# A change to a kernel

A Trainium2 kernel in raw Bass. Each change is traced through the code before it is run; then its result is given, and at the end why.

## The inputs

From the reference program:

~~~python
D_MODEL = 1024
BATCH = 1
SEQ = 256
DEPTH = 1
HEAD_DIM = 64
SB_HEADS = 8
DIL_GROUPS = ((128, 1), (512, 4), (2048, 16))
DIL_HEADS_PER_GROUP = 4
N_DIL_GROUPS = len(DIL_GROUPS)
DIL_HEADS = DIL_HEADS_PER_GROUP * N_DIL_GROUPS
SB_WIDTH = SB_HEADS * HEAD_DIM
DIL_WIDTH = DIL_HEADS * HEAD_DIM
DIL_OUT_WIDTH = DIL_HEADS_PER_GROUP * HEAD_DIM
IN_COLS = 3 * SB_WIDTH + 3 * DIL_WIDTH + 2 * D_MODEL
Q_BLOCK = 128
ROPE_THETA = 10000.0
PEER_HEADS = 8
PEER_NKEYS = 128
PEER_EXPERTS = PEER_NKEYS * PEER_NKEYS
PEER_QDIM = 256
PEER_HALF = PEER_QDIM // 2
PEER_TOPK = 16
PEER_TOKEN_CHUNK = 128
N_MOD = 6
EPS = 1e-6
PLE_DIM = 256
SGU_CHUNK = 128
SGU_GROUPS = 8
SGU_WIDTH = D_MODEL
SGU_GROUP_DIM = SGU_WIDTH // SGU_GROUPS
ATT_HEADS = 16
ATT_WIDTH = ATT_HEADS * HEAD_DIM
MOBA_BLOCK = 256
MOBA_TOPK = 3
Q_CHUNK = 64
REL_BUCKETS = 32
REL_MAX_DIST = 1024
D_FF = 4 * D_MODEL
SPLITS = (SGU_WIDTH, SGU_WIDTH, ATT_WIDTH, ATT_WIDTH, ATT_WIDTH, D_MODEL, D_MODEL)
def setup_inputs(seed=0):
    out = dict(first_inputs(seed))
    for name, value in second_inputs(seed + 1).items():
        if name != "x":
            out[name + "_2"] = value
    return out
def setup_inputs(seed=0):
    import zlib
    import numpy as np
    out = dict(_drawn_inputs(seed))
    spreads = {}
    factors = {'b_ada': 5.446,
     'g_mix': 8.0,
     'g_ffn': 6.124,
     'ln_v_g_2': 4.943,
     'ln_v_b_2': 8.0,
     'norm_ple_g_2': 26.278}
    for name, (base, spread) in spreads.items():
        noise = np.random.default_rng([zlib.crc32(name.encode()), seed]).standard_normal(out[name].shape)
        drawn = base * np.exp(spread * noise) if base else spread * noise
        out[name] = __import__('jax').numpy.asarray(drawn.astype(out[name].dtype))
    for name, factor in factors.items():
        out[name] = (out[name] * factor).astype(out[name].dtype)
    return out
~~~

## The kernel

This version passes the check below. Parts that the changes do not touch are left out, as marked.

~~~python
from contextlib import ExitStack
import numpy as np
import concourse.bass as bass
from concourse import mybir
F32 = mybir.dt.float32
U32 = mybir.dt.uint32
ALU = mybir.AluOpType
ACT = mybir.ActivationFunctionType
AX = mybir.AxisListType
P = 128
T, D = 256, 1024
TT, KC = T // P, D // P
HD = 64
SBW, DILW = 512, 768
SB_PAIRS = SBW // P
DIL_G, DIL_HP = 3, 2
DIL_RATE = (1, 4, 16)
DIL_WIN = (128, 512, 2048)
NH, NK, TOPK = 8, 128, 16
NU = TT * NH
DFF = 4096
AH = 16
NBUCK = 32
PLE = 256
EPS = 1e-6
SCALE = HD ** -0.5
# ... lines 27 to 36 stand in the diff
BANKS = ("M0", "M1", "SA", "S0", "S1", "T0", "T1", "OT")
VECTORS = ("g_mix", "g_ffn", "g_final", "norm_mix_g_2", "norm_ffn_g_2", "norm_ple_g_2", "norm_final_g_2")
STICKS = [(s, j) for lo in (0, 2) for s in ("sq", "sk") for j in (lo, lo + 1)]
FIRST = list(STICKS)
FIRST += [("sv", j) for j in range(SB_PAIRS)]
FIRST += [(s, x) for x in range(6) for s in ("dq", "dk")]
FIRST += [("dv", j) for j in range(6)]
FIRST += [(s, c) for c in range(KC) for s in ("ga", "gb")]
FIRST += [("br0", c) for c in range(KC)]
FIRST += [("out0", c) for c in range(KC)]
GUESTS = [("ldv", j) for j in range(4)] + [("q1", half) for half in (0, 1)]
FIRST += [("q0", half) for half in (0, 1)] + GUESTS
FIRST += [("lsv", j) for j in range(SB_PAIRS)]
FIRST += [("lga", 0), ("lgb", 0)]
GROUPS = [("v0", 4), ("v1", 4), ("bq0", 4), ("bk0", 4), ("bq1", 4), ("bk1", 4), ("va0", 4), ("va1", 4), ("u0", 4), ("u1", 4),
          ("ga0", 4), ("ga1", 4), ("gb0", 4), ("gb1", 4), ("plp", 2), ("wo0", 4), ("wo1", 4)]
GROUPS += [(f"ff1{g}", 4) for g in range(8)] + [("ff20", 16), ("ff21", 16), ("ple0", 4), ("ple1", 4)]
WINDOW = {name: w for w, (name, _) in enumerate(GROUPS)}
QUARTERS = sum(n for _, n in GROUPS)
LEAD = 8
def head_of(u):
    return u if u < NH else NU - 1 - u
SPREAD = 8
TURN_AT, turn_here = [], 0
for n in range(LEAD + QUARTERS):
    if turn_here > NH * TOPK or n % 16 == 15 and n // 16 < SPREAD:
        TURN_AT.append(None)
    else:
        TURN_AT.append(turn_here)
# ... lines 66 to 75 stand in the diff
def late_gates(phase):
    return [(("lga", "lgb")[n % 2], n // 2) for n in range(4 * (phase + 1), 4 * (phase + 2))]
SHARED = len(FIRST)
for phase in range(-1, NH - 1):
# ... lines 80 to 131 stand in the diff
class Steps:
    def __init__(self, sem):
        self.sem, self.n, self.reg, self.per, self.at = sem, 0, None, 0, 0
    def tick(self):
        self.n += 1
        return self.sem
    def now(self):
        return self.n if self.reg is None else self.reg * self.per + self.n
    def enter(self, reg, per):
        self.reg, self.per, self.at = reg, per, self.n
    def leave(self, bodies):
        assert self.n - self.at == self.per, (self.n - self.at, self.per)
        self.n, self.reg = self.at + bodies * self.per, None
def build(nc, A, K, out):
    with ExitStack() as ctx:
        def sb(name, shape, dt=F32):
            return ctx.enter_context(nc.sbuf_tensor(name, shape, dt))
        def sem(name):
            return ctx.enter_context(nc.semaphore(name))
        idents = sb("ident", [P, 4 * HALF])
        ident, swap, twice = idents[:, 0:P], idents[:, HALF:HALF + P], idents[:, P + HALF:P + 2 * HALF]
        ones = sb("ones", [P, P])
        eps_cols = sb("eps", [P, 2])
        eps, eps4 = eps_cols[:, 0:1], eps_cols[:, 1:2]
        xT = sb("xT", [P, KC, T])
# ... lines 157 to 162 left out
        ring = sb("ring", [P, RING, KC, P])
        NVEC = len(VECTORS) * KC
        vecT = sb("vecT", [P, NVEC + 6 * KC])
        col = {n: vecT[:, KC * i:KC * (i + 1)] for i, n in enumerate(VECTORS)}
# ... lines 167 to 174 left out
        keysT = sb("keysT", [P, 2 * NH, NK])
# ... lines 176 to 178 left out
        def carve(*shape, dt=F32):
            n = int(np.prod(shape))
# ... lines 181 to 183 left out
            if dt is not F32:
# ... lines 185 to 192 left out
        qs, ks = carve(SB_PAIRS, T), carve(SB_PAIRS, T)
        vs = carve(TT, SBW)
        at_dil = carved[0]
        roped = carve(DIL_G * DIL_HP, 2, T)
        vd = carve(TT, DILW)
        osb, odl = carve(SB_PAIRS, T), carve(DIL_HP, T)
# ... lines 199 to 203 left out
        dil_neg = carve(DIL_G * 384)
# ... lines 205 to 212 left out
        own_rows = carve(OWN, 2 * D)
# ... lines 214 to 244 left out
        row_slots = [own_rows[:, n, :] for n in range(OWN)]
        row_slots += [b[:, :, :].rearrange("p c t -> p (c t)") for b in (tmp, merged)]
        row_slots += [ring[:, n:n + 2, :, :].rearrange("p s c n -> p (s c n)") for n in range(0, VR, 2)]
        ada_slots = [arena[:, lo:lo + KC * 512].rearrange("p (b k) -> p b k", k=D)
                     for lo in (at_rows, at_rows + KC * 512, at_gate, at_dil)]
# ... lines 250 to 269 left out
        assert carved[0] <= at_attention, carved[0]
        carved[0] = at_attention
        rel1 = carve(AH, T)
        s1, p1 = carve(2, 1024), carve(2, 1024)
        y_b = qk_tok.rearrange("p a n -> p (a n)")
        ple = sgu_v, tmp[:, 4:8, :].rearrange("p a t -> p (a t)")
        o_tok = sgu_u
        k2T = xT
        z2 = merged[:, 0:2, :].rearrange("p a t -> p (a t)")
        sq2 = merged[:, 2:4, :].rearrange("p a t -> p (a t)")
        sguT = tmp[:, 0:4, :].rearrange("p a t -> p (a t)").rearrange("p (c t) -> p c t", t=P)
        pT = roots
        gt2_diag = sgu_u.rearrange("p (c t) -> p c t", t=P)
        products = sgu_v, v_att[:, 1, :]
        sgu_mask = z2[:, 0:P]
        ps = {b: None for b in BANKS}
        for b in ("M0", "M1", "SA"):
            ps[b] = ctx.enter_context(nc.psum_tensor(f"ps_{b}", [P, 512], F32))[:, :]
        wide = ctx.enter_context(nc.psum_tensor("ps_S", [P, 1024], F32))
        ps["S0"], ps["S1"] = wide[:, 0:512], wide[:, 512:1024]
        twin = ctx.enter_context(nc.psum_tensor("ps_T", [P, 1024], F32))
        ps["T0"], ps["T1"] = twin[:, 0:512], twin[:, 512:1024]
        ps["OT"] = ctx.enter_context(nc.psum_tensor("ps_OT", [P, 512], F32))[:, :]
        done = {b: sem(f"done_{b}") for b in BANKS}
        free = {b: sem(f"free_{b}") for b in BANKS}
# ... lines 295 to 301 stand in the diff
        ada_in = [sem(f"ada_in{s}") for s in range(2)]
        ada_used, mod_ready, c_in = sem("ada_used"), sem("mod_ready"), sem("c_in")
        setup_done, silu_half, silu_ready = sem("setup_done"), sem("silu_half"), sem("silu_ready")
        sq_ready, squared, squares_ready = sem("sq_ready"), sem("squared"), sem("squares_ready")
        scaled, h_norm1, h_norm2, h_high = sem("scaled"), sem("h_norm1"), sem("h_norm2"), sem("h_high")
        stick_z, stick_e, stick_ln, stick_sp, stick_d, stick_p = (
            sem(n) for n in ("stick_z", "stick_e", "stick_ln", "stick_sp", "stick_d", "stick_p"))
        roped_ready, swapped_in = sem("roped_ready"), [sem(f"swapped_in{n}") for n in range(2)]
        dil_max, dil_exp, dil_inv, dil_p = sem("dil_max"), sem("dil_exp"), sem("dil_inv"), sem("dil_p")
        merged_tile, x_out1 = sem("merged_tile"), sem("x_out1")
        gain_ready, first_sum, first_sqrt, shift_scored = (
            sem(n) for n in ("gain_ready", "first_sum", "first_sqrt", "shift_scored"))
        idx_ready, best_ready, gate_exp = sem("idx_ready"), sem("best_ready"), sem("gate_exp")
        rows_in = [sem(f"rows_in{s}") for s in range(ROW_SLOTS)]
        dotted, v_used, y_high = sem("dotted"), sem("v_used"), sem("y_high")
        act_arg, act_tanh, wgt_ready, diag_ready = sem("act_arg"), sem("act_tanh"), sem("wgt_ready"), sem("diag_ready")
        w_used = sem("w_used")
        tables_in, mask_in, sgu_ready = sem("tables_in"), sem("mask_in"), sem("sgu_ready")
        diag2_ready, vec_a_in, vec_b_in = sem("diag2_ready"), sem("vec_a_in"), sem("vec_b_in")
        x_sum, root_3, x_mid, root_4, r4_ready = (sem(n) for n in ("x_sum", "root_3", "x_mid", "root_4", "r4_ready"))
        gelu_sq, gelu_arg, gelu_th, gelu_done = (sem(n) for n in ("gelu_sq", "gelu_arg", "gelu_th", "gelu_done"))
        ln_mean, ln_root, v_normed = sem("ln_mean"), sem("ln_root"), sem("v_normed")
        soft_max, soft_exp, soft_inverse = sem("soft_max"), sem("soft_exp"), sem("soft_inverse")
        gate_th, gate_used, merged2 = sem("gate_th"), sem("gate_used"), sem("merged2")
        x_out2, x_ff2, root_6, r6_ready = sem("x_out2"), sem("x_ff2"), sem("root_6"), sem("r6_ready")
        ple_th, ple_used, x_ple, last_sq, r7_ready = (sem(n) for n in ("ple_th", "ple_used", "x_ple", "last_sq", "r7_ready"))
        sum_ready, root_7 = sem("sum_ready"), sem("root_7")
        o_gained, o_ready = sem("o_gained"), sem("o_ready")
        rel1_in = sem("rel1_in")
        out_done = sem("out_done")
        dve_step, act_step = sem("dve_step"), sem("act_step")
        def last_tanh(lo, hi):
            return z2 if hi <= 512 else sq2[:, lo - 512:hi - 512]
# ... lines 335 to 337 left out
        w_in_v = tile_view("w_in")
        w_ada_v = A["w_ada"].rearrange("b p k -> p b k")
        w_br_v, w_out_v, w_pq_v = tile_view("w_br"), tile_view("w_out"), tile_view("w_pq")
        w_second_v = tile_view("w_second")
# ... lines 342 to 356 left out
            return row_slots[ROW_SLOT[n][0]][:, D:2 * D]
        def landed_rows(n):
            return rows_in[ROW_SLOT[n][0]], 16 * ROW_SLOT[n][1]
        def row_taken(n):
            return v_used, n + 1
        def tile_tok(t):
            return slice(t * P, (t + 1) * P)
        def slots(lo, n):
            return ring[:, lo:lo + n] if lo < RING else guests[:, lo - RING:lo - RING + n]
        @block.tensor
        def _(pe):
            mm = nc.tensor.matmul
            projections = [0]
            def claim(bank, name):
                n = claims[bank]
                claims[bank] += 1
                use[name] = (bank, n)
                if n > 0:
                    pe.wait_ge(free[bank], n)
                return ps[bank]
            def claim_m(name):
                projections[0] += 1
                return claim(f"M{(projections[0] + 1) % 2}", name)
            def finish(m, name):
# ... lines 381 to 387 stand in the diff
                w = tile(name)
                for c in range(KC):
                    m = mm(bank[:, 0:T], w[:, c, :], hT[:, c, :], start=c == 0, stop=c == KC - 1)
                finish(m, name)
            def stick_part(i, c):
                name, b, lo = STICKS[i], ("M0", "M1", "T0", "T1")[i // 2], i % 2 * T
                if c == i % 2 == 0:
                    claims[b] += 1
                use[name] = (b, claims[b] - 1)
                w = tile(name)
                pe.wait_ge(h_norm1, c + 1)
                m = mm(ps[b][:, lo:lo + T], w[:, c, :], hT[:, c, :], start=i % 2 == c == 0, stop=i % 2 == 1 and c == KC - 1)
                if c == KC - 1 and i % 2 == 1:
                    finish(m, name)
            def values(name, tt, tiles):
                bank = claim_m(name)
                for t in tiles:
                    tile(t)
                lo, n = SLOT[tiles[0]][0], len(tiles)
                for c in range(KC):
                    m = mm(bank[:, 0:n * P], hT[:, c, tile_tok(tt)], slots(lo, n)[:, :, c, :],
                           start=c == 0, stop=c == KC - 1)
                finish(m, name)
            def head_rows(hh):
                return slice(HD * (hh % 2), HD * (hh % 2) + HD)
            def stick_scores0():
                for j in range(SB_PAIRS):
# ... lines 415 to 417 left out
                for j in range(SB_PAIRS):
                    for g in range(2):
                        r = head_rows(g)
                        m = mm(banks[g][:, j * P:(j + 1) * P], ks[r, j, 0:P], qs[r, j, 0:P], start=True, stop=True)
                        if j == SB_PAIRS - 1:
# ... lines 423 to 427 left out
            def stick_out0():
                bank = claim("OT", "stick0")
                pe.wait_ge(*emptied(("sv", 0)))
                for g in range(2):
                    r = head_rows(g)
                    pe.wait_ge(stick_p, g + 1)
                    for j in range(SB_PAIRS):
# ... lines 435 to 438 left out
            def stick_scores1(g):
                r = head_rows(g)
                for b, keys, name in (("S0", 0, "score1k0"), ("S1", 1, "score1k1")):
                    bank = claim(b, (name, g))
                    for j in range(SB_PAIRS):
# ... lines 444 to 451 left out
            def stick_out1(g):
# ... lines 453 to 457 left out
                for j in range(SB_PAIRS):
# ... lines 459 to 463 left out
            def pair(i, g):
                return DIL_G * i + g
            def dil_scores0(i, h):
                bank = claim(("SA", "S0")[h], ("dil0", i, h))
                pe.wait_ge(roped_ready, pair(i, DIL_G - 1) + 1)
                r = head_rows(h)
                for g in range(DIL_G):
                    x = pair(i, g)
                    m = mm(bank[:, g * P:(g + 1) * P], roped[r, x, 0, 0:P], roped[r, x, 1, 0:P], start=True, stop=True)
                finish(m, ("dil0", i, h))
            def dil_turn0(i, h):
                bank = claim(f"T{h}", ("turn0", i, h))
                pe.wait_ge(dil_p, 2 * i + h + 1)
                for g in range(DIL_G):
                    m = nc.tensor.transpose(bank[:, g * P:(g + 1) * P], sd[:, h, g * P:(g + 1) * P], ident[:, :])
                finish(m, ("turn0", i, h))
            def dil_out0(i):
                bank = claim("OT", ("dilo0", i))
                pe.wait_ge(*emptied(("dvB", 0)))
                for h in range(2):
                    r = head_rows(h)
                    pe.wait_ge(*emptied(("turn0", i, h)))
                    for g in range(DIL_G):
                        at = (2 * g + i) * P + h * HD
                        m = mm(bank[r, 0:P], vd[:, 0, at:at + HD], pt[:, h, g * P:(g + 1) * P],
                               start=g == 0, stop=g == DIL_G - 1)
                finish(m, ("dilo0", i))
            def dil_scores1(i, h):
                low, high = claim("S0", ("dil1a", i, h)), claim("S1", ("dil1b", i, h))
                r = head_rows(h)
                for g in range(DIL_G):
                    x = pair(i, g)
# ... lines 496 to 499 left out
            def dil_turn1(i, h):
                pe.wait_ge(dil_p, 4 + 2 * i + h + 1)
                for part, b in enumerate(("SA", "S0")):
# ... lines 503 to 507 left out
            def dil_out1(i):
# ... lines 509 to 511 left out
                for h in range(2):
# ... lines 513 to 515 left out
                    for g in range(DIL_G):
# ... lines 517 to 565 left out
            def query(u, half):
                t, h = divmod(u, NH)
                name = (f"q{u}", half)
                bank = claim_m(name) if u < NH + 2 else claim("SA", name)
                w = tile(name)
                for c in range(KC):
                    if u in (1, NH) and half == 0:
# ... lines 573 to 575 left out
            def scores(u):
                bank = claim("OT", ("sub", u))
                for half in range(2):
                    pe.wait_ge(*emptied((f"q{u}", half)))
                    m = mm(bank[:, half * NK:(half + 1) * NK], qT[:, 2 * (u % 2) + half, :],
                           keysT[:, 2 * head_of(u) + half, :], start=True, stop=True)
# ... lines 582 to 594 left out
            def accumulate(n):
                t, at = divmod(n, NH * TOPK)
                first, last = at == 0, at == NH * TOPK - 1
# ... lines 598 to 649 left out
            values(("sv", 0), 0, [("sv", j) for j in range(SB_PAIRS)])
            both_tiles(("dq", 0))
            stick_sums0(0)
            stick_sums0(1)
            both_tiles(("dk", 0))
            stick_out0()
            both_tiles(("dq", 1))
            both_tiles(("dk", 1))
            both_tiles(("dq", 2))
            both_tiles(("dk", 2))
            both_tiles(("dq", 3))
            both_tiles(("dk", 3))
            both_tiles(("dq", 4))
            both_tiles(("dk", 4))
# ... lines 664 to 666 left out
            both_tiles(("dq", 5))
            both_tiles(("dk", 5))
            four, two = [("dv", n) for n in range(4)], [("dv", n) for n in (4, 5)]
            values(("dvA", 0), 0, four)
            dil_turn0(0, 0)
            values(("dvB", 0), 0, two)
            dil_turn0(0, 1)
            values(("dvB", 1), 1, two)
            dil_out0(0)
            for c in range(KC):
                tile_gate(0, ("ga", c))
                tile_gate(0, ("gb", c))
# ... lines 679 to 706 left out
            values(("ldvA", 1), 1, [("ldv", j) for j in range(4)])
# ... lines 708 to 712 left out
            values(("lsvA", 1), 1, [("lsv", j) for j in (0, 1)])
            values(("lsvB", 1), 1, [("lsv", j) for j in (2, 3)])
            def beside(phase, k):
# ... lines 716 to 755 left out
                if phase < 3 and k in (1, 4, 9, 12):
                    tile_gate(1, late_gates(phase)[(1, 4, 9, 12).index(k)])
                if phase + 3 < NU:
# ... lines 759 to 762 left out
            for n in range(NH * TOPK):
# ... lines 764 to 769 left out
            def turn(t, name, sources):
                bank = claim(turned(t, turns[0]), name)
                turns[0] += 1
                for n, src in enumerate(sources):
                    m = nc.tensor.transpose(bank[:, n * P:(n + 1) * P], src, ident[:, :])
# ... lines 775 to 789 left out
            def last_half(number):
                for name, lo, hi in LAST[1][1:]:
                    bank = claim_m((name, 1))
                    for q in range(4):
                        w = tile(("w1", number + q)).rearrange("p c n -> p (c n)").rearrange("p (c n) -> p c n", n=512)
                        for c in range(2):
                            m = mm(bank[:, 0:hi - lo], h_b[:, 2 * q + c, :], w[:, c, lo - 512:hi - 512],
# ... lines 797 to 815 left out
            def second_out(t, a):
# ... lines 817 to 824 left out
                for g in range(2):
                    for jj in range(2):
                        i, h = 2 * g + jj, 2 * jj + g
                        at = a * 256 + h * HD
                        for keys in range(t + 1):
                            n = i * (t + 1) + keys
                            for lo in (0, HALF):
                                m = mm(bank[lo:lo + HALF, h * HD:(h + 1) * HD], p[:, n * P + lo:n * P + lo + HALF],
# ... lines 833 to 883 left out
            def second_block(t, step):
# ... lines 885 to 896 left out
                for w, (name, count) in enumerate(GROUPS):
# ... lines 898 to 903 left out
                    for q in range(count):
                        if name == "plp":
                            if t == 1:
                                number += 1
                                pieces(t, w, q)
                                continue
# ... lines 910 to 928 left out
            places = iter(range(LEAD + QUARTERS))
            def gather_step():
                turn_here = TURN_AT[next(places)]
                if turn_here is None:
                    return
                n = NH * TOPK + turn_here
                if turn_here < NH * TOPK:
                    beside(n // TOPK - 1, n % TOPK)
                for r in due(n):
                    accumulate(r)
            def no_step():
                pass
            second_block(0, gather_step)
            second_block(1, no_step)
        def last_use(name):
            what, n = name
            if what == "q7":
                return ("q8", n)
            if what == "sv":
                return ("sv", 0)
            if what == "lsv":
                return ("lsvA" if n < 2 else "lsvB", 1)
            if what == "dv":
                return ("dvA", 0) if n < 4 else ("dvB", 1)
            if what == "ldv":
                return ("ldvA", 1)
            return name
        @block.sync
        def _(eng):
            eng.dma_start(vecT[:, :], K["vecT"]).then_inc(vec_in, 16)
            eng.dma_start(xT[:, :, :].rearrange("p c t -> p (c t)"), A["x"]).then_inc(x_in, 16)
            eng.dma_start(silu_row, A["c"].partition_broadcast(P)).then_inc(c_in, 16)
# ... lines 961 to 983 stand in the diff
                    if name in GUESTS:
                        eng.wait_ge(ada_used, 16 + 4 * (7 if slot - RING < 4 else 8))
                    else:
# ... lines 987 to 994 stand in the diff
                    eng.wait_ge(*row_taken(landings[OWN + LENT + slot // 2][-1]))
                elif held is None:
                    return
                elif held[0] in ("w0", "w1") and isinstance(quarter_done[held], int):
                    eng.wait_ge(w_used, quarter_done[held])
                elif held[0] in ("w0", "w1"):
                    eng.wait_ge(*produced(quarter_done[held]))
                else:
                    eng.wait_ge(*produced(last_use(held)))
            def first_blocks(c):
                for s in range(2):
                    eng.dma_start(ada_slots[c // 2][:, 2 * (c % 2) + s, :], w_ada_v[:, KC * s + c, :]).then_inc(first_in[s][c], 16)
            first_blocks(0)
            first_tiles(0, 4)
            first_blocks(1)
            first_blocks(2)
            first_tiles(4, 8)
            for c in range(3, KC):
                first_blocks(c)
            first_tiles(8, 12)
            for dst, n in ((tri, "tri"), (stick_neg, "stick_neg")):
                eng.dma_start(dst, K[n]).then_inc(const_in, 16)
            for dst, n in ((cosT, "cos"), (sinT, "sin"), (dil_neg, "dil_neg"), (iota, "iota")):
                eng.dma_start(dst, K[n]).then_inc(const2_in, 16)
            eng.dma_start(idents[:, :], K["ident"]).then_inc(ident_in, 16)
            eng.dma_start(keysT[:, :, :].rearrange("p a b -> p (a b)"), A["peer_keys"]).then_inc(key_in, 16)
            first_tiles(12, FIRST.index(("q9", 0)))
            eng.wait_ge(*produced(("out1", KC - 1)))
            eng.wait_ge(*row_block_there(1, KC - 1))
            eng.dma_start(sgu_mask, K["sgu_mask"]).then_inc(mask_in, 16)
            eng.dma_start(sguT.rearrange("p a b -> p (a b)"), A["w_sgu_spatial_2"]).then_inc(mask_in, 16)
            eng.dma_start(pT[:, :, :].rearrange("p a b -> p (a b)"), A["p_2"]).then_inc(tables_in, 16)
            eng.dma_start(rel0.rearrange("p a b -> p (a b)"), A["rel0"]).then_inc(tables_in, 16)
            eng.dma_start(bsT, A["b_sgu_spatial_2"]).then_inc(tables_in, 16)
            eng.dma_start(vec_a, A["g_final"].partition_broadcast(P)).then_inc(vec_a_in, 16)
            eng.dma_start(vec_b, A["ln_v_g_2"].partition_broadcast(P)).then_inc(vec_b_in, 16)
            first_tiles(FIRST.index(("q9", 0)), ALONE + 4)
            eng.wait_ge(v_used, NU * TOPK)
            eng.dma_start(rel1.rearrange("p a b -> p (a b)"), A["rel1"]).then_inc(rel1_in, 16)
            first_tiles(ALONE + 4, len(FIRST))
            eng.wait_ge(o_ready, 2)
            eng.dma_start(out[0, tile_tok(1), 512:1024], o_tok[:, 512:1024]).then_inc(out_done, 16)
        @block.gpsimd
        def _(pool):
            nc.gpsimd.memset(ones[:, :], 1.0).then_inc(setup_done, 1)
# ... lines 1040 to 1046 stand in the diff
                pool.wait_ge(ada_used, 4 * (ch - 3) if ch < 6 else 16 + 4 * (ch - 5))
                pool.dma_start(ada_slots[ch % 2], w_ada_v[:, 4 * ch:4 * ch + 4, :]).then_inc(ada_in[ch % 2], 16)
            def gather(n):
                u, k = divmod(n, TOPK)
                s, _, held = ROW_SLOT[n]
                if s == OWN and held is None:
                    pool.wait_ge(h_norm2, KC // 2)
                    pool.wait_ge(h_high, KC // 2)
                elif held is not None:
                    pool.wait_ge(*row_taken(held))
                elif s < OWN:
                    for name in GUESTS[2 * s:2 * s + 2]:
                        pool.wait_ge(*produced(last_use(name)))
                elif s >= OWN + LENT:
                    for slot in (2 * (s - OWN - LENT), 2 * (s - OWN - LENT) + 1):
                        name = [name for name in FIRST[:SHARED] if SLOT[name][0] == slot][-1]
                        pool.wait_ge(*produced(last_use(name)))
                pool.indirect_dma_start(row_slots[s], None, A["peer_uv"],
                                        bass.IndirectOffsetOnAxis(ap=expert[:, u % 3, k:k + 1], axis=0))\
                    .then_inc(rows_in[s], 16)
            for u in range(NU):
                pool.wait_ge(idx_ready, u + 1 if u == 0 else u + 3)
                for k in range(TOPK):
                    if u == 0 and k in (1, 8):
                        pool.wait_ge(idx_ready, 2 if k == 1 else 3)
                    gather(u * TOPK + k)
        @block.scalar
        def _(act):
# ... lines 1075 to 1079 left out
            def own():
                act.wait_ge(st.sem, st.now())
# ... lines 1082 to 1152 left out
            def diagonal(n):
                u, k = divmod(n, TOPK)
# ... lines 1155 to 1182 left out
            def dil_raw(x):
                if x > 1:
                    act.wait_ge(roped_ready, x - 1)
                copy(("dq", x), raw[:, x % 2, 0, :])
                copy(("dk", x), raw[:, x % 2, 1, :])
                act.wait_ge(*emptied(("dq", x)))
                act.wait_ge(*emptied(("dk", x)))
                for lo in range(0, P, HD // 2):
                    to = lo + HD // 2 if lo % HD == 0 else lo - HD // 2
                    act.dma_start(swapped[to:to + HD // 2, x % 2], raw[lo:lo + HD // 2, x % 2]).then_inc(swapped_in[x % 2], 16)
# ... lines 1193 to 1214 left out
            for c in range(KC):
                for s, name in enumerate((("ga", c), ("gb", c))):
# ... lines 1217 to 1259 left out
            def beside(phase, k):
# ... lines 1261 to 1324 left out
                if phase < 3 and k in (2, 5, 10, 13):
                    name = late_gates(phase)[(2, 5, 10, 13).index(k)]
                    gate_tile(1, ("lga", "lgb").index(name[0]), name[1], name)
                if phase + 3 < NU:
# ... lines 1329 to 1332 left out
            def gather_turn(n):
                if n < NU * TOPK:
                    beside(n // TOPK - 1, n % TOPK)
                    if n % TOPK == 12 and n // TOPK + 1 < NU:
# ... lines 1337 to 1341 left out
            for n in range(NH * TOPK):
                gather_turn(n)
            def square_sum(t, src, junk, at, done_after=None):
                m = F(junk, src, ACT.Square, accum_out=col2[:, at:at + 1])
                return m
            def root(src, dst, signal, bias):
                F(col2[:, dst:dst + 1], col2[:, src:src + 1], ACT.Sqrt, bias=bias, scale=1.0 / D).then_inc(signal, 1)
# ... lines 1349 to 1392 left out
            def taken(t, w, q):
                at = (w, q)
                if q == 0 and w in (1, 2, 9, 10):
                    n = (1, 2, 9, 10).index(w)
                    gelu_take(("v0", "v1", "u0", "u1")[n], t, n)
                elif q == 2 and w in (1, 2, 9, 10):
                    gelu_tanh2(t, (1, 2, 9, 10).index(w))
# ... lines 1400 to 1505 left out
            def ple_tanh(t, part):
                name, lo, hi = LAST[t][part]
                act.wait_ge(r6_ready, t + 1)
                act.wait_ge(*produced((name, t)))
                F(last_tanh(lo, hi), ps[use[(name, t)][0]][:, 0:hi - lo], ACT.Tanh, scale=col2[:, R6H:R6H + 1])\
# ... lines 1511 to 1513 left out
            def last_squares(t, part):
                _, lo, hi = LAST[t][part]
                act.wait_ge(x_ple, 2 * t + part + 1)
                square_sum(t, x_tok[:, t, lo:hi], v_att[:, 1, lo:hi], X7_SQ + part).then_inc(last_sq, 1)
            def second_block(t, step):
# ... lines 1519 to 1531 left out
                for w, (name, count) in enumerate(GROUPS):
# ... lines 1533 to 1555 left out
            places = iter(range(LEAD + QUARTERS))
            def gather_step():
                turn_here = TURN_AT[next(places)]
                if turn_here is not None:
                    gather_turn(NH * TOPK + turn_here)
# ... lines 1561 to 1565 left out
        def _(dve):
            st = Steps(dve_step)
            V = nc.vector
            def own():
                dve.wait_ge(st.sem, st.now())
            def mod_dot(slot, at, b, weight):
                w = ada_slots[slot][:, at, :]
# ... lines 1573 to 1622 left out
            def turn_pair(x):
                if x > 0:
                    dve.wait_ge(roped_ready, x)
                for s in range(2):
                    dve.wait_ge(*emptied((("dq", "dk")[s], x)))
# ... lines 1628 to 1641 left out
            def dil_mask1(i, h):
                for part, (name, lo, hi) in enumerate((("dil1a", 0, 512), ("dil1b", 512, 768))):
                    dve.wait_ge(*produced((name, i, h)))
                    V.scalar_tensor_tensor(sd[:, h, lo:hi], ps[f"S{part}"][:, 0:hi - lo], SCALE,
                                           dil_neg[:, 384 + lo:384 + hi], ALU.mult, ALU.add)\
# ... lines 1647 to 1653 left out
            def merge(t, c):
# ... lines 1655 to 1658 left out
                dve.wait_ge(*emptied((("gb", "lgb")[t], c)))
# ... lines 1660 to 1699 left out
            def top8(vals, idx, src):
                own()
                V.max(vals[:, 0:8], src).then_inc(st.tick(), 1)
                own()
                V.max_index(idx[:, 0:8], vals[:, 0:8], src).then_inc(st.tick(), 1)
            def next8(vals, idx, src, work):
                V.match_replace(work, vals[:, 0:8], src, LOWEST).then_inc(st.tick(), 1)
# ... lines 1707 to 1710 left out
            def top16(vals, idx, src, work):
                top8(vals, idx, src)
                next8(vals, idx, src, work)
# ... lines 1714 to 1733 left out
            def route_index(u, lo=0, hi=TOPK):
                n, ks = hi - lo, slice(lo, hi)
                own()
                if hi == TOPK:
# ... lines 1738 to 1768 left out
            def dot(n):
                u, k = divmod(n, TOPK)
                if n % (NH * TOPK) == 0:
                    for half in range(2):
                        dve.wait_ge(*emptied(("rows", u // NH, half)))
                dve.wait_ge(*landed_rows(n))
                V.scalar_tensor_tensor(up_row(n), up_row(n), 1.0, h_rows[u // NH], ALU.mult, ALU.mult,
# ... lines 1776 to 1876 left out
            def beside(phase, k):
# ... lines 1878 to 1914 left out
                if phase == NH - 2 and k in (12, 15):
                    route_half(NH + 1, k // 15)
                u = phase + 2
                if u < NU:
                    if k in (1, 3) and u != NH + 1:
# ... lines 1920 to 1924 left out
            def gather_turn(n):
                if n % 2 == 0 and n > 0:
                    weigh(n - 1)
                if n < NU * TOPK:
                    beside(n // TOPK - 1, n % TOPK)
                if n < NU * TOPK:
                    if n % TOPK == 14 and n // TOPK + 1 < NU:
# ... lines 1932 to 2084 left out
            def ple_add(t, part):
                _, lo, hi = LAST[t][part]
                th, xs = last_tanh(lo, hi), x_tok[:, t, lo:hi]
                dve.wait_ge(ple_th, 2 * t + part + 1)
                dve.wait_ge(*emptied((f"plp{lo // 512}", t)))
                V.scalar_tensor_tensor(th, th, 1.0, ple[t][:, lo:hi], ALU.add, ALU.mult).then_inc(st.tick(), 1)
# ... lines 2091 to 2100 left out
            def added(t, w, q):
                at = (w, q)
                if w in (1, 2, 9, 10) and q in (1, 3):
                    n = (1, 2, 9, 10).index(w)
# ... lines 2105 to 2167 left out
            def second_block(t, step):
# ... lines 2169 to 2184 left out
                for w, (name, count) in enumerate(GROUPS):
# ... lines 2186 to 2191 left out
                for part in range(1, len(LAST[t])):
                    ple_add(t, part)
                    if part == len(LAST[t]) - 1:
                        _, lo, hi = LAST[t][part]
                        dve.wait_ge(x_ple, 2 * t + part + 1)
                        V.scalar_tensor_tensor(v_att[:, 1, lo:hi], x_tok[:, t, lo:hi], 1.0, x_tok[:, t, lo:hi], ALU.mult, ALU.mult,
# ... lines 2198 to 2207 left out
            for n in range(NH * TOPK):
                gather_turn(n)
            places = iter(range(LEAD + QUARTERS))
            def gather_step():
                turn_here = TURN_AT[next(places)]
                if turn_here is not None:
                    gather_turn(NH * TOPK + turn_here)
# ... lines 2215 to 2218 left out
def shape_constants():
    f = np.float32
    p, t = np.arange(P), np.arange(T)
    half = HD // 2
    inv = (f(10000.0) ** (-np.arange(half, dtype=f) / f(half))).astype(f)
    ang = (t.astype(f)[:, None] * inv[None, :]).astype(f)
    K = {"ident": np.eye(P, dtype=f)[:, np.r_[0:P, 0:HALF, 0:HALF]], "tri": (p[:, None] >= p[None, :]).astype(f),
         "cos": np.cos(ang).astype(f).T[p % half], "sin": np.sin(ang).astype(f).T[p % half]}
    K["ident"][:, P + HALF:] += np.eye(P, dtype=f)[:, HALF:]
    K["sin"] *= np.where(p % HD < half, -1, 1).astype(f)[:, None]
    before = np.where(p[:, None] < p[None, :], 0, NEG)
    K["stick_neg"] = before.astype(f)
    dist0, dist1 = p[:, None] - p[None, :], P + p[:, None] - t[None, :]
    ok = [[(d >= 0) & (d <= w) & (d % r == 0) for w, r in zip(DIL_WIN, DIL_RATE)] for d in (dist0, dist1)]
    K["dil_neg"] = np.concatenate([np.where(m, 0, NEG) for part in ok for m in part], 1).astype(f)
    K["sgu_mask"] = (p[:, None] <= p[None, :]).astype(f)
    K["iota"] = np.broadcast_to(np.arange(TOPK), (P, TOPK)).astype(f)
    return {n: np.ascontiguousarray(a) for n, a in K.items()}
def rel_index():
    d = (P + np.arange(P))[:, None] - np.arange(T)[None, :]
    n = np.maximum(d, 0)
    f = np.float32
    exact = NBUCK // 2
    large = exact + (np.log(np.maximum(n, exact).astype(f) / f(exact)) / f(np.log(1024 / exact)) * f(exact)).astype(np.int32)
    bucket = np.where(n < exact, n, np.minimum(large, NBUCK - 1))
    return np.where(d >= 0, bucket, NBUCK)
def column_tiles(w, width=P):
    k, n = w.shape
    return w.reshape(k // P, P, n // width, width).transpose(2, 1, 0, 3).reshape(n // width, P, k // P * width)
# ... lines 2248 to 2253 stand in the diff
    vec = np.concatenate(vectors, 0).T
    for name in VECTORS[:-1]:
        if name != "g_final":
            x.pop(name)
    x["norm_final_g_2"] = x["norm_final_g_2"].reshape(D)
    x["x"] = x["x"][0].reshape(T, KC, P).transpose(2, 1, 0).reshape(P, KC * T)
    x["peer_uv"] = np.concatenate([x.pop("peer_u")[0], x.pop("peer_v")[0]], 1)
    x["p_2"] = x["p_2"][0, 0].reshape(T, 2, P).transpose(2, 1, 0).reshape(P, 2 * T)
    x["peer_keys"] = x["peer_keys"][0].transpose(3, 0, 1, 2).reshape(P, 2 * NH * NK)
    x["w_sgu_spatial_2"] = x["w_sgu_spatial_2"][0].transpose(2, 0, 1).reshape(P, KC * P)
    table = np.concatenate([x.pop("rel_bias_2"), np.full((1, AH), NEG, np.float32)], 0)
    rel = table[rel_index()].transpose(0, 2, 1)
    x["rel0"] = rel[:, :, P:].reshape(P, AH * P)
    x["rel1"] = rel.reshape(P, AH * T)
# ... lines 2268 to 2285 stand in the diff
    from concourse.bass_utils import run_bass_kernel_spmd as run
    nc = bacc.Bacc("TRN2", target_bir_lowering=False, num_devices=1)
    arrays, A, K = {}, {}, {}
    laid, vec = lay_out(inputs)
    for name, value in laid.items():
        arrays[f"in_{name}"] = np.ascontiguousarray(value)
        A[name] = nc.dram_tensor(f"in_{name}", arrays[f"in_{name}"].shape, F32, kind="ExternalInput").ap()
    constants = shape_constants()
    constants["vecT"] = vec
    for name, value in constants.items():
        arrays[f"const_{name}"] = np.ascontiguousarray(value)
        K[name] = nc.dram_tensor(f"const_{name}", value.shape, F32, kind="ExternalInput").ap()
    out = nc.dram_tensor("out", (1, T, D), F32, kind="ExternalOutput").ap()
    build(nc, A, K, out)
    r = run(nc, [arrays], core_ids=[0])
    return r.results[0]["out"]
~~~

## The check

Each version is built for the chip and then run in the instruction-level simulator with its race detector on. The run must end, and the outputs must be finite and agree with the reference within bounds. A version can fail by a data race, a semaphore race, a deadlock, NaN or inf, wrong values, a read of memory that it has not written, or a refusal by the build. The simulator fills memory that was never written with NaN and refuses most reads of bytes that still belong to an earlier tile.

## Change 1, to the kernel above

~~~diff
--- before.py
+++ after.py
@@ -27,10 +27,10 @@
 GELU_A, GELU_C = 0.044715, float(np.sqrt(2.0 / np.pi))
 NEG = -1e30
 LOWEST = -3.0e38
-RING, OPENING = 13, 12
-OWN, LENT, VR = 3, 2, 8
+RING = 12
+OWN, LENT, VR = 3, 2, 6
 ROW_SLOTS = OWN + LENT + VR // 2
-EARLY = 62
+EARLY = 63
 LAG = 2
 ARENA = 28272
 SECOND_END = 18254
@@ -66,10 +66,10 @@
         turn_here += 1
 def due(n):
     return [n - LAG] if LAG <= n < NU * TOPK else list(range(n - LAG, n)) if n == NU * TOPK else []
-OPENERS, CYCLES = (4, 6, 0, 1, 3, 2, 7, 8), ((4, 6, 0, 1, 3, 2, 7, 8, 5), (6, 0, 1, 2, 7, 8, 5))
+OPENERS, CYCLES = (4, 6, 0, 1, 3, 2, 7), ((4, 6, 0, 1, 3, 2, 7, 5), (6, 0, 1, 2, 7, 5))
 ROW_SLOT, landings = [], {s: [] for s in range(ROW_SLOTS)}
 for n in range(NU * TOPK):
-    s = (OPENERS + 6 * CYCLES[0])[n] if n < EARLY else CYCLES[1][(n - EARLY) % 7]
+    s = (OPENERS + 7 * CYCLES[0])[n] if n < EARLY else CYCLES[1][(n - EARLY) % len(CYCLES[1])]
     ROW_SLOT.append((s, len(landings[s]) + 1, landings[s][-1] if landings[s] else None))
     landings[s].append(n)
 HALF = P // 2
@@ -80,52 +80,53 @@
     u = phase + 3
     if phase in (3, 4):
         what = "br1" if phase == 3 else "out1"
-        FIRST += [(what, c) for c in range(3)] + [(f"q{u}", 0), (what, 3), (f"q{u}", 1)] + [(what, c) for c in range(4, KC)]
+        FIRST += [(what, c) for c in range(4)] + [(f"q{u}", 0), (f"q{u}", 1)] + [(what, c) for c in range(4, KC)]
     elif phase < 3:
         FIRST += late_gates(phase)[2 if phase < 0 else 0:2] + [(f"q{u}", 0), (f"q{u}", 1)] + late_gates(phase)[2:]
     else:
         FIRST += [(f"q{u}", 0), (f"q{u}", 1)]
 TURNS = 0
-for n in range(LEAD + QUARTERS):
+for n in range(0, LEAD + QUARTERS, 2):
+    turns_here = [t for t in TURN_AT[n:n + 2] if t is not None]
+    for t in turns_here:
+        if t // TOPK + NH + 2 < NU and t % TOPK == 5:
+            FIRST += [(f"q{t // TOPK + NH + 2}", half) for half in (0, 1)]
     if n >= LEAD:
-        FIRST.append(("w0", n - LEAD))
-    if TURN_AT[n] is not None:
-        if TURNS // TOPK + NH + 2 < NU and TURNS % TOPK in (5, 7):
-            FIRST.append((f"q{TURNS // TOPK + NH + 2}", TURNS % TOPK // 7))
-        TURNS += 1
+        FIRST += [("w0", n - LEAD), ("w0", n - LEAD + 1)]
+    TURNS += len(turns_here)
 assert TURNS == NH * TOPK + 1
 ALONE = len(FIRST)
 PLP = range(sum(n for _, n in GROUPS[:WINDOW["plp"]]), sum(n for _, n in GROUPS[:WINDOW["plp"] + 1]))
 FIRST += [("w1", n) for n in range(QUARTERS) if n not in PLP]
 LATE = ALONE - 12
+PAIRS = RING // 2
 KEPT = {("q8", half): ("q7", half) for half in (0, 1)}
 SLOT, BEFORE = {}, {}
-loads, held = [0] * (RING + len(GUESTS)), [None] * RING
-order = list(range(OPENING))
-for n, name in enumerate(FIRST):
+loads, held = [0] * (PAIRS + len(GUESTS) // 2), [None] * PAIRS
+order = list(range(PAIRS))
+for n in range(0, len(FIRST), 2):
+    pair = FIRST[n:n + 2]
     if n == SHARED:
-        order = [RING - 1] + list(range(VR, RING - 1))
+        order = [4, 5, 3]
     elif n == LATE:
-        by_last_row = sorted(range(VR // 2), key=lambda s: landings[OWN + LENT + s][-1])
-        order = [2 * s + i for s in by_last_row for i in (0, 1)] + order
-    if name in KEPT:
-        SLOT[name] = SLOT[KEPT[name]]
-        order.append(SLOT[name][0])
-        continue
-    if name in GUESTS:
-        s = RING + GUESTS.index(name)
-        loads[s] += 1
-        SLOT[name] = (s, 16)
-        continue
-    if name == ("lga", 0):
-        order = [0, 1]
-    s = order.pop(0)
-    if name not in KEPT.values():
-        order.append(s)
-    loads[s] += 1
-    SLOT[name] = (s, 16 * loads[s])
-    BEFORE[name] = held[s]
-    held[s] = name
+        order = sorted(range(VR // 2), key=lambda s: landings[OWN + LENT + s][-1]) + order
+    if pair[0] in KEPT:
+        p = SLOT[KEPT[pair[0]]][0] // 2
+        order.append(p)
+    elif pair[0] in GUESTS:
+        p = PAIRS + GUESTS.index(pair[0]) // 2
+        loads[p] += 1
+    else:
+        if pair[0] == ("lga", 0):
+            order = [0]
+        p = order.pop(0)
+        if pair[0] not in KEPT.values():
+            order.append(p)
+        loads[p] += 1
+        BEFORE[pair[0]] = held[p]
+        held[p] = pair[1]
+    for i, name in enumerate(pair):
+        SLOT[name] = (2 * p + i, 16 * loads[p])
 (X3_SQ, X3_ROOT, R3, X4_SQ, X4_ROOT, R4, R4H, LN_PART, _, LN_SUM, LN_NEG, LN_SQ, LN_ROOT, LN_INV, X5_SQ, _, X5_SUM, R5,
  X6_SQ, _, X6_SUM, X6_ROOT, R6, R6H, X7_SQ, _, _, X7_SUM, X7_ROOT, R7) = range(30)
 LAST = ((("ple0", 0, 512), ("ple1", 512, 1024)), (("ple0", 0, 512), ("ple1", 512, 768), ("ple1b", 768, 1024)))
@@ -295,7 +296,7 @@
         claims = {b: 0 for b in BANKS}
         use = {}
         quarter_done = {}
-        tile_in = [sem(f"tile_in{s}") for s in range(RING + len(GUESTS))]
+        tile_in = [sem(f"tile_in{s}") for s in range(PAIRS + len(GUESTS) // 2)]
         vec_in, ident_in, x_in, key_in, const_in, const2_in = (
             sem(n) for n in ("vec_in", "ident_in", "x_in", "key_in", "const_in", "const2_in"))
         first_in = [[sem(f"first_in{s}_{c}") for c in range(KC)] for s in range(2)]
@@ -381,7 +382,10 @@
                 m.then_inc(done[use[name][0]], 1)
             def tile(name):
                 slot, landed = SLOT[name]
-                pe.wait_ge(tile_in[slot], landed)
+                pe.wait_ge(tile_in[slot // 2], landed)
+                if name[0] in ("br0", "br1"):
+                    both = slots(slot // 2 * 2, 2).rearrange("p s c n -> p (s c n)")
+                    return both[:, slot % 2 * 6 * P:(slot % 2 + 1) * 6 * P].rearrange("p (c n) -> p c n", n=P)
                 return slots(slot, 1)[:, 0]
             def both_tiles(name):
                 bank = claim_m(name)
@@ -961,23 +965,22 @@
             def source(name):
                 what, n = name
                 if what in ("sq", "sk", "sv", "lsv"):
-                    return w_in_v[:, ("q", "k", "v").index(what[-1]) * SB_PAIRS + n, :]
-                if what in ("dq", "dk"):
-                    i, g = divmod(n, DIL_G)
-                    return w_in_v[:, 12 + 6 * ("dq", "dk").index(what) + 2 * g + i, :]
+                    return w_in_v[:, 2 * ("q", "k", "v").index(what[-1]) + n // 2, :]
+                if what == "dq":
+                    return w_in_v[:, 6 + n, :]
                 if what in ("dv", "ldv"):
-                    return w_in_v[:, 24 + n, :]
-                if what[-2:] in ("ga", "gb"):
-                    return w_in_v[:, 30 + KC * ("ga", "gb").index(what[-2:]) + n, :]
+                    return w_in_v[:, 12 + n // 2, :]
+                if what in ("ga", "lga"):
+                    return w_in_v[:, 15 + n, :]
                 if what in ("br0", "br1"):
-                    return w_br_v[:, n, :]
+                    return w_br_v[:, n // 2, :]
                 if what in ("out0", "out1"):
-                    return w_out_v[:, n, :]
+                    return w_out_v[:, n // 2, :]
                 if what in ("w0", "w1"):
-                    return w_second_v[:, n, :]
-                return w_pq_v[:, 2 * head_of(int(what[1:])) + n, :]
+                    return w_second_v[:, n // 2, :]
+                return w_pq_v[:, head_of(int(what[1:])), :]
             def first_tiles(lo, hi):
-                for name in FIRST[lo:hi]:
+                for name in FIRST[lo:hi:2]:
                     if name in KEPT:
                         continue
                     slot, _ = SLOT[name]
@@ -987,8 +990,8 @@
                         free_slot(name, slot)
                     src = source(name)
                     n = src.shape[1]
-                    to = slots(slot, 1).rearrange("p s c n -> p (s c n)")[:, 0:n]
-                    eng.dma_start(to, src).then_inc(tile_in[slot], 16)
+                    to = slots(slot, 2).rearrange("p s c n -> p (s c n)")[:, 0:n]
+                    eng.dma_start(to, src).then_inc(tile_in[slot // 2], 16)
             def free_slot(name, slot):
                 held = BEFORE[name]
                 if name[0] in ("w0", "w1") and slot < VR and held[0] not in ("w0", "w1"):
@@ -1040,7 +1043,7 @@
             nc.gpsimd.memset(eps, EPS).then_inc(setup_done, 1)
             nc.gpsimd.memset(eps4, 4 * EPS).then_inc(setup_done, 1)
             slot, landed = SLOT[STICKS[-1]]
-            pool.wait_ge(tile_in[slot], landed)
+            pool.wait_ge(tile_in[slot // 2], landed)
             pool.wait_ge(first_in[1][KC - 1], 16)
             pool.wait_ge(*produced(STICKS[-1]))
             for ch in range(4, 12):
@@ -2248,6 +2251,12 @@
 def quarter_tiles(w):
     k, n = w.shape
     return w.reshape(k // 256, 2, P, n // 512, 512).transpose(3, 0, 2, 1, 4).reshape(n // 512, k // 256, P, 2 * 512)
+def in_pairs(tiles, order=None):
+    tiles = tiles[list(range(len(tiles))) if order is None else order]
+    return tiles.reshape(len(tiles) // 2, 2, P, -1).transpose(0, 2, 1, 3).reshape(len(tiles) // 2, P, -1)
+def in_order():
+    dilated = [12 + 6 * s + 2 * (x % DIL_G) + x // DIL_G for x in range(6) for s in range(2)]
+    return list(range(12)) + dilated + list(range(24, 30)) + [30 + KC * s + c for c in range(KC) for s in range(2)]
 def lay_out(inputs):
     x = {n: np.asarray(v) for n, v in inputs.items()}
     vectors = [x[n].reshape(KC, P) for n in VECTORS] + [x.pop("b_ada")[0].reshape(6 * KC, P)]
@@ -2268,18 +2277,19 @@
     x["b_sgu_spatial_2"] = x["b_sgu_spatial_2"][0].T
     for name in ("ln_v_g_2", "ln_v_b_2"):
         x[name] = x[name][0]
-    for name in ("w_in", "w_out", "w_pq"):
-        x[name] = column_tiles(x[name][0])
+    x["w_in"] = in_pairs(column_tiles(x["w_in"][0]), in_order())
+    for name in ("w_out", "w_pq"):
+        x[name] = in_pairs(column_tiles(x[name][0]))
     x["c"] = x["c"].reshape(D)
     x["w_ada"] = x["w_ada"][0].T.reshape(6 * KC, P, D)
-    x["w_br"] = column_tiles(np.concatenate([x.pop("w_sb_o")[0], x.pop("w_dil_o")[0]], 0))
+    x["w_br"] = in_pairs(column_tiles(np.concatenate([x.pop("w_sb_o")[0], x.pop("w_dil_o")[0]], 0)))
     w_in2 = quarter_tiles(x.pop("w_in_2")[0])
     order = [2, 3, 4, 6, 5, 7, 8, 9, 0, 1, 10, 11, 12, 13]
     parts = [w_in2[g] for g in order]
     parts += list(quarter_tiles(x.pop("w_ple_proj_2")[0])) + list(quarter_tiles(x.pop("w_out_2")[0]))
     parts += list(quarter_tiles(x.pop("w_ff1_2")[0])) + list(quarter_tiles(x.pop("w_ff2_2")[0]))
     parts += list(quarter_tiles(x.pop("w_ple_gate_2")[0]))
-    x["w_second"] = np.concatenate(parts, 0)
+    x["w_second"] = in_pairs(np.concatenate(parts, 0))
     return x, vec
 def kernel(**inputs):
     import concourse.bacc as bacc
~~~

### Trace

1. Hunks in order.
 - Constants: RING 13→12, VR 8→6 (ROW_SLOTS 9→8), EARLY 62→63, OPENING removed. LAG stays 2.
 - Row slots: OPENERS has 7 entries; CYCLES have 8 and 6; the modulus follows the length.
 - FIRST: br1/out1 order, query pairs and `w0` pairs regrouped; SLOT/BEFORE are now computed per pair of ring slots, with `order` holding pairs.
 - `tile_in`: one semaphore per pair; `tile()` waits on `tile_in[slot // 2]`; br0/br1 tiles are cut out of the joined pair.
 - `source`, `first_tiles`: one DMA per pair into `slots(slot, 2)`.
 - Pool: its opening wait uses the pair semaphore.
 - Host: `in_pairs` and `in_order` relay w_in, w_out, w_pq, w_br and w_second.

2. Does every pair in FIRST match one host pair? STICKS give (sq0,sq1),(sk0,sk1),(sq2,sq3),(sk2,sk3): indices `2*idx + n//2` = 0,2,1,3, and the first 12 tiles are in natural order, so q sits at 0,1, k at 2,3, v at 4,5. For dq x the source is 6+x; `in_order` puts 12+2*(x%3)+x//3 and the same plus 6 there, which equals the removed `12 + 6*s + 2*g + i`. dv begins at tile 24, pair 12; gates at tile 30, pair 15. Counts up to SHARED are 8+4+12+6+16+8+8+2+6+4+2 = 76, even. Phases add fours, twelves and twos; QUARTERS is 40+16+2+8+32+32+8 = 138, even; PLP is 56..57. No pair straddles two sources.

3. Does the br cut fit? Each br tile has (512+256)/128 = 6 chunks of 128, so 768 columns, and the pair has 1536. The DMA writes columns 0:1536 of a 2048-column pair; the second tile is read at 768:1536. `slot % 2` is 0 or 1 because `SLOT` is 2p+i. This closes.

4. Do semaphore counts hold? `loads[p]` rises once per pair DMA, each giving 16, and both names get `16 * loads[p]`. q8 keeps q7's p, which is not appended to `order` until q8 is met, so its landing count is still q7's. One DMA per pair is in flight, since the next waits in `free_slot` for the holder's use. Closes.

5. Is a pair freed only after both halves are read? `held[p] = pair[1]`, and printed consumption takes the second later: dq then dk, ga then gb, q half 0 then 1, w0 number ascending. `last_use` covers sv and dv as groups. The lines setting `quarter_done` are left out, but the key is the higher quarter.

6. First row landings in the ring. The non-guest pairs before q0 number 31, so indices 27..30 are out0 and index 30 takes pair 0; q0 takes pair 1, lsv pairs 2 and 3, and lga0/lgb0 pair 0 by `order = [0]`. Row slots 5,6,7 are pairs 0,1,2. Row 1 (slot 6) waits for q0; row 6 (slot 7) for lsvA; slot 5 first appears at n=14 and waits for lgb0, which the PE uses at k=4 of phase -1. Nothing later is needed by turn 4. Closes. After SHARED, `order = [4, 5, 3]` keeps off those pairs.

7. EARLY: 7 + 7*8 = 63, so the list is exactly long enough. The last uses of the lent slots are n=55 (slot 4) and n=59 (slot 3), whose rows are accumulated at turns 57 and 61, before phase 3 starts at n=64. Some of the waits in `merge` are left out.

8. Queries during the second block with three pairs: t=21 sits at place 22, so q11 is loaded before w0 14,15. The third pair after q11, w0 18,19, waits for q11. The query lines are left out; the removed FIRST code placed the halves at turns 5 and 7 of sixteen, that is by place 24, while w0 18 is at place 26. No conflict shows.

9. Hand the ring back to weights. LATE = ALONE-12. The last query insertion is at t=85, so FIRST's last twelve before ALONE are w0 126..137. At LATE, `order` is the row pairs sorted by last landing, followed by the rest, so w0 126,127 take the first row pair. Last landings: (253-63)%6 = 190%6 = 4 → slot 7; (254-63)%6 = 5 → slot 5; (255-63)%6 = 0 → slot 6. Sorted pairs are 2 (row 253), 0 (row 254), 1 (row 255).

10. What does w0 126 wait for? In `free_slot`, slot 4 < VR and the holder is not a w tile, so the sync queue runs `eng.wait_ge(*row_taken(landings[OWN + LENT + slot // 2][-1]))` with row 253: `v_used` ≥ 254. The PE reaches accumulate(253) through `due(n)` = [n-2] at n=255, that is turn 127.

11. At which place is turn 127? TURN_AT has a None at places 15,31,...,127, eight in all, so TURN_AT[128] = 120 and TURN_AT[135] = 127; TURN_AT[136] = 128, which accumulates 254 and 255.

12. At which place does the PE read w0 126? FIRST pairs place n with w0 n-LEAD, so 126 goes with place 134. With 8 lead steps and one per quarter, 134 steps (0..133) precede this tile, or 135 (0..134) if the step comes before the tile. In both cases place 135 has not run, so at most row 252 is accumulated and `v_used` is at most 253. The exact loop lines (885 to 928) are left out, but both positions give the same result.

13. Is this new? Previously (n-62)%7 made the last ring landings 249 (slot 8), 250 (slot 5), 251 (slot 6) and 255 (slot 7). w0 126 needed row 249, accumulated at turn 123, place 131, before place 134; w0 132 needed row 255, place 136, before place 140. The old order therefore closed with margin. The new cycle of six moves the first requirement from place 131 to 135, while LATE remains 12.

14. Can anything break the wait? The PE stands in `pe.wait_ge(tile_in[slot // 2], landed)` for w0 126; the sync queue stands at `v_used` ≥ 254 before issuing that DMA; the PE supplies 254 only after passing that tile. The Trainium skill's overview gives each engine its own instruction stream with semaphores between them, so the PE does not step over its wait to a later accumulate. The lines in `accumulate` that increment `v_used` are left out, but `row_taken` counts one per row, and the row's V half is consumed there.

15. Layouts, pair counts and first landings close. The fault met is a cycle near the end of the first token tile's second block: w0 126 waits for row 253, whose consumption lies after w0 126 on the PE. The remaining doubt is the unprinted placement of the steps. The forecast is a hang rather than wrong values.

Verdict before the run: it deadlocks (chance of passing: 17 in 100).

### Result

The version deadlocked.

~~~text
DeadlockException: Deadlock detected!
simulate(): machine quiescent with 26 timeline(s) still parked — deadlock:
  core 0 I-11376: parked on SemWait { wait: SyncWait { sync_type: semaphore, id: 107, ant_name: Some("done_OT"), wait_mode: sem_ge_imm, wait_value: Some(46), wait_reg: None }, receive_overhead_ns: 7 }
  core 0 I-11634: parked on SemWait { wait: SyncWait { sync_type: semaphore, id: 96, ant_name: Some("barrier_Pool_Activation_PE_DVE_SP_gather"), wait_mode: sem_ge_imm, wait_value: Some(4), wait_reg: None }, receive_overhead_ns: 8 }
  core 0 I-4057: parked on SemWait { wait: SyncWait { sync_type: semaphore, id: 118, ant_name: Some("tile_in2"), wait_mode: sem_ge_imm, wait_value: Some(112), wait_reg: None }, receive_overhead_ns: 29 }
  core 0 I-5179: parked on SemWait { wait: SyncWait { sync_type: semaphore, id: 193, ant_name: Some("v_used"), wait_mode: sem_ge_imm, wait_value: Some(254), wait_reg: None }, receive_overhead_ns: 0 }
  core 0 I-8076: parked on SemWait { wait: SyncWait { sync_type: semaphore, id: 105, ant_name: Some("done_T0"), wait_mode: sem_ge_imm, wait_value: Some(8), wait_reg: None }, receive_overhead_ns: 8 }
[cut]
~~~

## Trying a fix

Steps 10 to 14 hold. `v_used` 254 is `w0` 126's DMA awaiting row 253; `tile_in2` 112 is 16 times pair 2's seventh load, the PE's wait. The message is cut after five entries. `LATE` must move; the new `CYCLES` can then stay.

~~~diff
--- before.py
+++ after.py
@@ -99,5 +99,5 @@
 PLP = range(sum(n for _, n in GROUPS[:WINDOW["plp"]]), sum(n for _, n in GROUPS[:WINDOW["plp"] + 1]))
 FIRST += [("w1", n) for n in range(QUARTERS) if n not in PLP]
-LATE = ALONE - 12
+LATE = ALONE - 8
 PAIRS = RING // 2
 KEPT = {("q8", half): ("q7", half) for half in (0, 1)}
~~~

Row pairs 2, 0 and 1 now go to `w0` 130, 132 and 134 at places 138, 140 and 142. Their rows are accumulated at places 135, 136 and 136, so the least margin is three places, as before the change. `w0` 126 and 128 stay on pairs 3 to 5, as earlier quarters did. 8 is even, so the step of two meets `LATE`. The risk is an unprinted wait in the second token tile, which the hang kept from running. Chance of passing: 86 in 100.

The patched version passed the check.

The run confirms the cause: moving `LATE` alone ends the deadlock, and the run shows no further fault. The patched version was not run on a chip. It cures the fault and keeps the six-pair ring and the new `CYCLES`. It gives up the row pairs for `w0` 126 and 128, which keep rotating over pairs 3 to 5. A reordered second cycle with earlier last landings is another place to mend.

## Why change 1 failed

The rule comes from the code: `free_slot` makes the sync queue wait on `row_taken(landings[...][-1])` when a second-block weight takes a ring pair that last held expert rows. That last row must be accumulated before the PE reaches the weight.

The cycle of seven protected `w0` 126, since its ring pair ended with a row consumed three places earlier. The cycle of six moved that consumption past the tile while `LATE` stayed.

A chip would hang as well: the waits are unsatisfiable, which the Trainium skill's page on debugging hangs lists as a cause.

The trace in hindsight. Steps 9 to 12 decided it, and step 13 names what protected the earlier kernel.

Step 2 is false in "Phases add fours, twelves and twos": phase -1 adds 4 tiles, phases 0 to 2 add 6, phases 3 and 4 add 10, and phases 5 and 6 add 2. All are even, so its pairing stands.

Steps 12 and 14 rested on left-out lines for the step placement and for the increments of `v_used`; the deadlock and the pass of the patched version bear out their conclusion. Steps 5, 7 and 8 also lean on unprinted lines.

To carry over. When ring slots shared by gathered rows and weight tiles are regrouped, or the row cycle or the place where weights take over the row slots is changed, recompute the last row landing of each slot and check that its consumption precedes, on the PE, the first weight tile that takes the slot.
